# A change to a kernel

A Trainium2 kernel in Tile. Each change is traced through the code before it is run; then its result is given, and at the end why.

## The inputs

From the reference program:

~~~python
D_MODEL = 1024
BATCH = 1
SEQ = 256
DEPTH = 2
CONV_DIM = 512
CONV_WIDTH = 3
RET_HEADS = 4
RET_HEAD_DIM = 128
RET_DIM = RET_HEADS * RET_HEAD_DIM
GLA_HEADS = 4
GLA_KEY_HEAD_DIM = 64
GLA_VAL_HEAD_DIM = 128
GLA_KEY_DIM = GLA_HEADS * GLA_KEY_HEAD_DIM
GLA_VAL_DIM = GLA_HEADS * GLA_VAL_HEAD_DIM
GLA_GATE_RANK = 16
GLA_GATE_TAU = 16.0
N_BRANCHES = 3
CHUNK = 64
D_FF = (((8 * D_MODEL + 2) // 3 + 255) // 256) * 256
ROPE_BASE = 10000.0
EPS = 1e-6
IN_COLS = 3 * CONV_DIM + 4 * RET_DIM + 2 * GLA_KEY_DIM + 2 * GLA_VAL_DIM + GLA_GATE_RANK + N_BRANCHES * D_MODEL
GRID_W = 64
CTX_LEN = 256
CONV_K = 31
MLSTM_HEADS = 4
MLSTM_DIM = 1024
MLSTM_HEAD_DIM = MLSTM_DIM // MLSTM_HEADS
MLSTM_CHUNK = 64
M_INIT = -1e30
ATTN_HEADS = 8
ATTN_KV_HEADS = 2
ATTN_GROUP = ATTN_HEADS // ATTN_KV_HEADS
ATTN_HEAD_DIM = 64
ATTN_DIM = ATTN_HEADS * ATTN_HEAD_DIM
KV_DIM = ATTN_KV_HEADS * ATTN_HEAD_DIM
Q_BLOCK = 128
ROPE_THETA = 10000.0
D_FF_2 = 2816
FFN_CONV_K = 3
N_BRANCH = 3
def setup_inputs(seed=0):
    out = dict(first_inputs(seed))
    for name, value in second_inputs(seed + 1).items():
        if name != "x":
            out[name + "_2"] = value
    return out
def setup_inputs(seed=0):
    import zlib
    import numpy as np
    out = dict(_drawn_inputs(seed))
    spreads = {}
    factors = {'ada_b_2': 4.141,
     'norm1_w_2': 8.0,
     'norm2_w_2': 8.0,
     'branch_gate_b_2': 8.0,
     'conv_dw_b_2': 8.0,
     'conv_ln_w_2': 8.0,
     'conv_ln_b_2': 8.0,
     'mlstm_norm_w_2': 8.0,
     'q_norm_w_2': 8.0,
     'k_norm_w_2': 8.0,
     'ffn_conv_b_2': 8.0}
    for name, (base, spread) in spreads.items():
        noise = np.random.default_rng([zlib.crc32(name.encode()), seed]).standard_normal(out[name].shape)
        drawn = base * np.exp(spread * noise) if base else spread * noise
        out[name] = jnp.asarray(drawn.astype(out[name].dtype))
    for name, factor in factors.items():
        out[name] = (out[name] * factor).astype(out[name].dtype)
    return out
~~~

## The kernel

This version passes the check below. Parts that the changes do not touch are left out, as marked.

~~~python
import math
from contextlib import ExitStack
import numpy as np
import concourse.bass as bass
from concourse import mybir
F32 = mybir.dt.float32
F32R = mybir.dt.float32r
I32 = mybir.dt.int32
U8 = mybir.dt.uint8
AF = mybir.ActivationFunctionType
ALU = mybir.AluOpType
AX = mybir.AxisListType
# ... lines 13 to 37 left out
class Vectors:
    def __init__(self):
        self.at, self.cols, self.n = {}, [], 0
    def add(self, name, a):
# ... lines 42 to 46 left out
        self.cols.append(a)
    def array(self):
        return np.ascontiguousarray(np.concatenate(self.cols, 0).T)
# ... lines 50 to 69 left out
class Kern:
    TEMPS = set(
        "acc sq xw r2 mn ab E ql kl on yt cu cy ang kk k1 x1 gm ga fc ft dp lns ct cg qn kd pT pr pre lf F m nA mh adr fc s1".split()
# ... lines 73 to 76 left out
    def __init__(self, tc, d, vec, stream, ada_stream, taps=None, parts=("b1", "b2")):
# ... lines 78 to 86 left out
        self.lanes = {"norm": [], "ret": [], "gla": [], "conv": [], "attn": [], "mlstm": []}
# ... lines 88 to 90 left out
    def nm(self, s):
        self.uid += 1
        return f"{s}{self.uid}"
    def u(self, name, dt=F32, n=512):
        if name in self.TEMPS:
            t = self.p_t.tile([128, 512], dt, tag="t", name=self.nm(name))
        else:
            t = self.p_u.tile([128, 512], dt, tag="u", name=self.nm(name))
        return t if n == 512 else t[:, 0:n]
    def uh(self, name, dt=F32):
        t = self.halves.pop((name, dt), None)
        if t is not None:
            return t[:, 256:512]
        t = self.halves[name, dt] = self.u(name, dt)
        return t[:, 0:256]
    def un(self, name, n, dt=F32):
        return self.u(name, dt) if n == 512 else self.uh(name, dt)
    def bu(self, name, dt=F32):
        return self.p_p.tile([128, 512], dt, tag="mp", name=self.nm(name))
    def hu(self, name, dt=F32R):
        return self.p_h.tile([128, 512], dt, tag="h", name=self.nm(name))
    def sm(self, name, n=16):
        return self.p_s.tile([128, 16], F32, tag="s", name=self.nm(name))[:, 0:n]
    def mm(self, name):
        return self.p_ps.tile([128, 512], F32, tag="mm", name=self.nm(name))
    def aux(self, name):
        return self.p_aux.tile([128, 512], F32, tag="aux", name=self.nm(name))
    def pv(self, name):
        return self.p_pv.tile([128, 512], F32, tag="pv", name=self.nm(name))
# ... lines 120 to 122 left out
    def cols(self, name):
# ... lines 124 to 128 left out
    def load(self, at, n, stream="stream"):
        with self.tc.high_priority(offset=self.PRE_DMA):
            raw = self.p_w.tile([128, 1024], F32, tag="raw", name=self.nm("raw"), bufs=self.RAW)[:, 0:n]
            self.nc.sync.dma_start(raw, self.d[stream][at : at + 128 * n].rearrange("(p n) -> p n", p=128))
        return raw
    def halve(self, raw, n):
        nc = self.nc
        with self.tc.high_priority(offset=self.PRE_SPLIT):
            hi = self.p_w.tile([128, 1024], F32R, tag="whi", name=self.nm("whi"))[:, 0:n]
            lo = self.p_w.tile([128, 1024], F32R, tag="wlo", name=self.nm("wlo"))[:, 0:n]
            nc.scalar.activation(hi, raw, AF.Copy)
            nc.vector.tensor_tensor(out=lo, in0=raw, in1=hi.bitcast(F32), op=ALU.subtract)
# ... lines 141 to 166 left out
        V = self.nc.vector
# ... lines 168 to 174 left out
    def squares(self, srcs, one=True):
        nc = self.nc
        sqs = []
        for j, s in enumerate(srcs):
            sq = self.u("sq")
            nc.scalar.activation(sq.rearrange("p (a t) -> p a t", a=2), s, AF.Square)
            sqs.append(sq)
            if j == 1:
                nc.gpsimd.tensor_tensor(out=sqs[0], in0=sqs[0], in1=sq, op=ALU.add)
            if j == 2 or one and j == 3:
                nc.vector.tensor_tensor(out=sq, in0=sqs[0 if j == 2 else 2], in1=sq, op=ALU.add)
            if j == 3 if one else j == 2:
                nc.vector.tensor_tensor(out=sq[:, 0:256], in0=sq[:, 0:256], in1=sq[:, 256:512], op=ALU.add)
        if one:
            return [sq[:, 0:256]]
        return [sqs[2][:, 0:256], sqs[3][:, 0:256], sqs[3][:, 256:512]]
    def rs_cols(self, parts, mean_ones):
        nc = self.nc
        V = nc.vector
        ps = self.aux("st")
        for i, p in enumerate(parts):
            for tt in range(2):
                nc.tensor.matmul(ps[:, 2 * tt : 2 * tt + 2], p[:, tt * 128 : (tt + 1) * 128], mean_ones, start=i + tt == 0, stop=i == len(parts) - 1 and tt == 1)
        return self.rs_diags(ps[:, 0:4:2])
    def rs_pair(self, x, scale):
        V = self.nc.vector
        h, y, t = self.sm("ms", 2), self.sm("rs", 2), self.sm("rst", 2)
        V.tensor_scalar(h, x, -0.5 * scale, -0.5 * EPS, ALU.mult, ALU.add)
        V.tensor_scalar(y.bitcast(I32), h.bitcast(I32), -0.5, float(0x5F3759DF - 0x40000000 - 0x400000), ALU.mult, ALU.add)
        for _ in range(3):
            for tt in range(2):
                c = slice(tt, tt + 1)
                V.scalar_tensor_tensor(t[:, c], y[:, c], h[:, c], y[:, c], ALU.mult, ALU.mult)
            V.scalar_tensor_tensor(y, t, 1.5, y, ALU.add, ALU.mult)
        return y
    def rs_diags(self, x):
        y = self.rs_pair(x, 1.0)
        dg = [self.dgt(), self.dgt()]
        for tt in range(2):
            self.nc.vector.tensor_scalar(dg[tt], self.ident, y[:, tt : tt + 1], None, ALU.mult)
        return dg
    def spread(self, dg):
        ps = self.aux("rsb")
        for t in range(2):
            self.nc.tensor.matmul(ps[:, t * 128 : (t + 1) * 128], self.ones, dg[t], start=True, stop=True)
        return ps[:, 0:256]
    def setup(self, es):
        tc, nc, d = self.tc, self.nc, self.d
        MS = bass.MemoryType
        self.PRE_DMA, self.PRE_SPLIT, self.PRE_NORM = 600, 150, 300
        self.p_c = es.enter_context(tc.tile_pool(name="pc", bufs=1))
        self.p_w = es.enter_context(tc.tile_pool(name="pw", bufs=3))
        self.p_s = es.enter_context(tc.tile_pool(name="psm", bufs=14))
        self.p_h = es.enter_context(tc.tile_pool(name="ph", bufs=12))
        self.p_u = es.enter_context(tc.tile_pool(name="pu", bufs=22))
        self.p_t = es.enter_context(tc.tile_pool(name="pt", bufs=7))
        self.p_g = es.enter_context(tc.tile_pool(name="pg", bufs=6))
        pool = lambda n, b: es.enter_context(tc.tile_pool(name=n, bufs=b))
        self.p_k = pool("pk", 1)
        self.p_v = pool("pv", 5)
        self.p_kc = pool("pkc", 4)
        self.p_p = pool("pp", 4)
        self.p_z = pool("pz", 2)
        self.p_g2 = pool("pg2", 2)
        self.p_ps = es.enter_context(tc.tile_pool(name="pps", bufs=3, space=MS.PSUM))
        self.p_aux = es.enter_context(tc.tile_pool(name="paux", bufs=3, space=MS.PSUM))
        self.p_pv = es.enter_context(tc.tile_pool(name="ppv", bufs=2, space=MS.PSUM))
        c = self.p_c
        self.xc = c.tile([128, 8, 512], F32, name="xc")
        self.vecs = c.tile([128, self.vec.n], F32, name="vecs")
        self.c2 = c.tile([128, 16], F32, name="c2")
        with tc.high_priority(offset=5000):
            nc.sync.dma_start(self.vecs[:, 0:8], d["vecs"][:, 0:8])
            for j in range(4):
                nc.sync.dma_start(self.x_pair(j), d["xT"][256 * j : 256 * j + 256].rearrange("(k p) t -> p k t", p=128))
        nc.scalar.dma_start(self.c2, d["c2"])
        nc.scalar.dma_start(self.vecs[:, 8:], d["vecs"][:, 8:])
        self.mats = c.tile([128, 128], F32, name="mats")
        nc.scalar.dma_start(self.mats, d["ident"])
        self.ident = self.mats
        self.one256 = c.tile([128, 256], F32, name="one256")
        nc.gpsimd.memset(self.one256, 1.0)
        self.ones = self.one256[:, 0:128]
        self.m1024 = c.tile([128, 2], F32, name="m1024")
        nc.gpsimd.memset(self.m1024, 1.0 / 1024)
        self.modc = c.tile([128, 8, 46], F32, name="modc")
        nc.gpsimd.memset(self.modc, 0.0)
        self.pick = c.tile([128, 16], F32, name="pick")
        nc.vector.tensor_reduce(self.pick, self.ident.rearrange("p (j r) -> p r j", j=4)[:, 0:16], AX.X, ALU.add)
        self.mods = c.tile([128, 2, 48, 2], F32, name="mods")
    def ada_prep(self):
        nc = self.nc
        c2 = self.c2.rearrange("p (s k) -> p k s", s=2)
        th = self.sm("cth", 16).rearrange("p (k s) -> p k s", s=2)
        nc.scalar.activation(th, c2, AF.Tanh, scale=0.5)
        nc.vector.scalar_tensor_tensor(th, th, 1.0, c2, ALU.add, ALU.mult)
        nc.vector.tensor_scalar(self.modc[:, :, 14:16], th, 0.5, None, ALU.mult)
    def ada_steps(self):
        nc = self.nc
        for ph in range(4):
            l, g0, ng = ph // 2, ph % 2 * 8, 8 - ph % 2 * 4
            ps = self.pv("ada")
            for i in range(ng):
                for q in range(2):
                    raws = [self.load(self.ada_stream.add("ada_w_2", l, (2 * q + r) * 256, 2, (g0 + i) * 512, 512), 1024, "ada_stream") for r in range(2)]
# ... lines 280 to 285 left out
            nc.scalar.activation(row, ps, AF.Copy)
# ... lines 287 to 290 left out
            b = self.cols(f"ada_b{l}")[:, 4 * g0 : 4 * (g0 + ng)].rearrange("p (g n) -> p g n", n=4)
            out = self.mods[:, l, 4 * g0 : 4 * (g0 + ng)].rearrange("p (g n) s -> p g n s", n=4)
            p4 = pt[:, 0:64].rearrange("p (n g s) -> p g n s", n=4, s=2)[:, 0:ng]
            nc.vector.tensor_tensor(out=out, in0=p4, in1=b[:, :, :, None].to_broadcast([128, ng, 4, 2]), op=ALU.add)
# ... lines 295 to 306 left out
    def b1_setup(self):
        kc = lambda: self.p_kc.tile([128, 512], F32, tag="kc", name=self.nm("kc"))
        self.rmask = [kc(), kc()]
        self.gmask = self.p_g2.tile([128, 8, 128], U8, tag="Am", name=self.nm("Am"))
# ... lines 311 to 323 left out
    def b1_tables(self):
        nc, d = self.nc, self.d
        pi_ = self.u("posi", I32, n=256)
        nc.scalar.dma_start(pi_, d["positions"].to_broadcast([128, 256]))
        V = nc.vector
# ... lines 329 to 336 left out
        def rnd(dst, src, scale):
            V.tensor_scalar(dst, src, scale, MAGIC, ALU.mult, ALU.add)
            V.tensor_scalar(dst, dst, MAGIC, None, ALU.subtract)
# ... lines 340 to 342 left out
        A = _bits(big, 5, 9)
# ... lines 344 to 377 left out
    def b1_norm(self, wname):
        A, V = self.nc.scalar, self.nc.vector
        st = {}
        hl = [(self.u("xh", F32R), self.u("xl", F32R)) for _ in range(4)]
        with self.tc.high_priority(offset=self.PRE_NORM):
            for j, (hi, lo) in enumerate(hl):
                for a in range(2):
                    sl, k = slice(a * 256, a * 256 + 256), 2 * j + a
                    A.activation(hi[:, sl], self.xc[:, k, 0:256], AF.Copy, scale=self.col(wname, k))
        with self.soon():
            for j, (hi, lo) in enumerate(hl):
                for a in range(2):
                    sl, k = slice(a * 256, a * 256 + 256), 2 * j + a
                    V.scalar_tensor_tensor(lo[:, sl], self.xc[:, k, 0:256], self.col(wname, k), hi[:, sl].bitcast(F32), ALU.mult, ALU.subtract)
        self.later("norm", self.b1_norm_rest(wname, st))
        return (*self.pairs(hl), st)
    def b1_norm_rest(self, wname, st):
        A, V = self.nc.scalar, self.nc.vector
# ... lines 396 to 403 left out
        for j in range(4):
            t = self.u("xw")
            for a in range(2):
                A.activation(t[:, a * 256 : a * 256 + 256], self.xc[:, 2 * j + a, 0:256], AF.Copy, scale=self.col(wname, 2 * j + a))
# ... lines 408 to 410 left out
        with self.tc.high_priority(offset=self.PRE_NORM):
            rs = self.spread(dg)
            st["rs"] = self.u("rsc", n=256)
            A.activation(st["rs"], rs, AF.Copy)
            for j in range(4):
                v3 = xw[j].rearrange("p (a t) -> p a t", a=2)
                V.tensor_tensor(out=v3, in0=rs[:, None, :].to_broadcast([128, 2, 256]), in1=v3, op=ALU.mult)
                A.activation(hl[j][0], xw[j], AF.Copy)
            for j in range(4):
                V.tensor_tensor(out=hl[j][1], in0=xw[j], in1=hl[j][0].bitcast(F32), op=ALU.subtract)
        st["HL"] = self.pairs(hl)
        yield
    def scaled(self, out, ps, st, by=1.0):
        rs = st["rs"][:, None, :].to_broadcast([128, 2, 256])
        v3 = lambda t: t.rearrange("p (a t) -> p a t", a=2)
        self.nc.vector.scalar_tensor_tensor(v3(out), v3(ps), by, rs, ALU.mult, ALU.mult)
    def b1_post(self, wname, proj):
        nc = self.nc
        A, V, G = nc.scalar, nc.vector, nc.gpsimd
        ms = []
        def pairs():
            for j in range(4):
                ps = proj(j)
                t = self.gu("mo")
                with self.tc.high_priority(offset=self.PRE_NORM):
                    yield ps.rearrange("p (a t) -> p a t", a=2)
                    for a in range(2):
                        A.activation(t[:, a * 256 : a * 256 + 256], ps[:, a * 256 : a * 256 + 256], AF.Copy, scale=self.col(wname, 2 * j + a))
# ... lines 439 to 444 left out
        mult = lambda j: V.tensor_tensor(out=ms[j], in0=rs[:, None, :].to_broadcast([128, 2, 256]), in1=ms[j], op=ALU.mult)
        add = lambda e, j: e.tensor_tensor(out=self.x_pair(j), in0=ms[j], in1=self.x_pair(j), op=ALU.add)
        with self.tc.high_priority(offset=self.PRE_NORM):
            mult(0)
            mult(1)
            add(G, 1)
            add(V, 0)
            mult(2)
            add(G, 2)
            mult(3)
            add(V, 3)
    def hl(self, src, name, scale=None, new=None):
        nc = self.nc
        hi, lo = [(new or self.u)(name + x, F32R) for x in "hl"]
        if scale is None:
            nc.scalar.activation(hi, src, AF.Copy)
            nc.vector.tensor_tensor(out=lo, in0=src, in1=hi.bitcast(F32), op=ALU.subtract)
        else:
            nc.scalar.activation(hi, src, AF.Copy, scale=scale)
            nc.vector.scalar_tensor_tensor(lo, src, scale, hi.bitcast(F32), ALU.mult, ALU.subtract)
# ... lines 465 to 505 left out
    def b1_layer(self, l, ahead):
        nc = self.nc
        V, A, G, T = nc.vector, nc.scalar, nc.gpsimd, nc.tensor
# ... lines 509 to 523 left out
        V.tensor_tensor(out=ga[0:16], in0=pa[0:16, 0:256], in1=st["rs"][0:16], op=ALU.mult)
        self.later("gla", self.gla_decay(l, ga, gla))
        self.scaled(gla["q"], pq, st, 0.125)
        self.scaled(gla["k"], pk, st)
        self.later("gla", self.gla_scores(gla))
        if l == 0:
            self.b1_tables()
            self.ada_prep()
            for i in range(2):
                for nm in ("ret_gn_w", "gla_gn_w"):
                    c = self.cols(f"{nm}{i}")
                    V.tensor_scalar(c, c, 0.5, None, ALU.mult)
        gv = []
        for g in range(2):
            ps = self.b1_tok(l, GV + 256 * g, H, L)
            t = self.u("gv")
            A.activation(t, ps, AF.Copy)
            gv.append(t)
        rot = {}
        for nm, c0 in (("q", RQ), ("k", RK)):
            for g in range(2):
# ... lines 545 to 547 left out
                bc = lambda t, lo=0, hi=128: t[lo:hi, None, :].to_broadcast([hi - lo, 2, 256])
# ... lines 549 to 552 left out
                G.tensor_tensor(out=t1, in0=t1, in1=t2, op=ALU.add)
                rot[nm, g] = t1
        rv = []
        for g in range(2):
            ps = self.b1_tok(l, RV + 256 * g, H, L)
            t = self.u("rv")
            A.activation(t, ps, AF.Copy)
            rv.append(t)
        yB, yC = [], []
        self.later("ret", self.ret_scores(rot, gla))
        sgr = [self.silu_gate(self.b1_pairT(l, RG + 256 * g, H, L)) for g in range(2)]
        self.later("ret", self.ret_out(l, gla, rv, sgr, yB))
        sgg = [self.silu_gate(self.b1_pairT(l, GR + 256 * g, H, L)) for g in range(2)]
        self.later("gla", self.gla_out(l, gla, gv, sgg, yC))
        yA = []
        for g in range(2):
            ps = self.b1_pairT(l, CU + 256 * g, H, L)
            cu = self.u("cu")
            A.activation(cu, ps, AF.Copy)
            ps = self.b1_pairT(l, CC + 256 * g, H, L)
            z = self.p_z.tile([128, 2, 288], F32, tag="z", name=self.nm("z"))
            G.memset(z[:, :, 0:2], 0.0)
# ... lines 575 to 591 left out
        def branch(b, j, y, gt):
# ... lines 593 to 600 left out
            if macc[j] is None:
                macc[j] = gt
            else:
                (V if b == 2 else G).tensor_tensor(out=macc[j], in0=macc[j], in1=gt, op=ALU.add)
# ... lines 605 to 615 left out
        for j in range(4):
# ... lines 617 to 620 left out
            A.activation(hi, macc[j], AF.Copy, scale=0.5)
            V.scalar_tensor_tensor(lo, macc[j], 0.5, hi.bitcast(F32), ALU.mult, ALU.subtract)
# ... lines 623 to 658 left out
    def gla_decay(self, l, ga, gla):
        nc = self.nc
        V, A, T = nc.vector, nc.scalar, nc.tensor
# ... lines 662 to 670 left out
        A.activation(ab, ab, AF.Exp, scale=-1.0)
        A.activation(ab, ab, AF.Ln, bias=1.0)
        V.tensor_tensor(out=mn, in0=mn, in1=ab, op=ALU.subtract)
# ... lines 674 to 679 left out
    def gla_scores(self, gla):
        nc = self.nc
        V, A, G, T = nc.vector, nc.scalar, nc.gpsimd, nc.tensor
# ... lines 683 to 687 left out
        for i, h in enumerate(lv):
            if h is None:
                q, k = gq, gk
            else:
# ... lines 692 to 695 left out
                V.tensor_tensor(out=e4, in0=c4, in1=c4[:, :, h - 1 : h].to_broadcast([128, 2 * n, 2 * h]), op=ALU.subtract)
# ... lines 697 to 700 left out
                G.tensor_tensor(out=k, in0=gk, in1=e, op=ALU.mult)
# ... lines 702 to 710 left out
            else:
# ... lines 712 to 716 left out
                for par, (_, ps) in enumerate(par2):
                    for jt in range(2):
                        dst = S[jt].rearrange("p (a b t) -> p a b t", a=2, b=2)[:, :, par, :]
                        src = ps[:, jt * 256 : jt * 256 + 256].rearrange("p (a t) -> p a t", a=2)
                        if h is None:
                            V.tensor_tensor(out=dst, in0=src, in1=self.ident[:, None, :].to_broadcast([128, 2, 128]), op=ALU.mult)
                        else:
                            V.copy_predicated(dst, self.gmask[:, i, None, :].to_broadcast([128, 2, 128]), src)
            yield
    def gn_finish(self, o_tok, wname, sg, center, name, res):
        nc = self.nc
        V, A, T = nc.vector, nc.scalar, nc.tensor
        on = []
        for tt in range(2):
# ... lines 731 to 733 left out
            if center:
# ... lines 735 to 737 left out
                V.tensor_tensor(out=c3, in0=o3, in1=mu[:, :, None].to_broadcast([128, 4, 128]), op=ALU.subtract)
            else:
                A.activation(c, o_tok[tt], AF.Copy)
# ... lines 741 to 747 left out
            V.tensor_tensor(out=c3, in0=c3, in1=y[:, :, None].to_broadcast([128, 4, 128]), op=ALU.mult)
# ... lines 749 to 751 left out
        for g in range(2):
            ps = self.aux("ot")
            for a in range(2):
                for tt in range(2):
                    T.transpose(ps[:, a * 256 + tt * 128 : a * 256 + tt * 128 + 128], on[tt][:, (2 * g + a) * 128 : (2 * g + a) * 128 + 128], self.ident)
# ... lines 757 to 759 left out
            for a in range(2):
                sl = slice(a * 256, a * 256 + 256)
                w = self.col(wname, 2 * g + a)
                A.activation(hi[:, sl], t[:, sl], AF.Copy, scale=w)
                V.scalar_tensor_tensor(lo[:, sl], t[:, sl], w, hi[:, sl].bitcast(F32), ALU.mult, ALU.subtract)
            res.append((hi, lo))
            yield
    def ret_scores(self, rot, st):
        nc = self.nc
        V, T = nc.vector, nc.tensor
# ... lines 770 to 782 left out
    def ret_out(self, l, st, rv, sgr, out):
        T = self.nc.tensor
        P = st["P"]
        o = [self.pv("ro"), self.pv("ro")]
        for tt in range(2):
            for h in range(4):
                vs = rv[h // 2]
                va = lambda jt: vs[:, jt * 256 + (h % 2) * 128 : jt * 256 + (h % 2) * 128 + 128]
                ps = o[tt][:, h * 128 : h * 128 + 128]
                T.matmul(ps, P[h][:, tt * 128 : tt * 128 + 128], va(0), start=True, stop=tt == 0)
                if tt:
                    T.matmul(ps, P[h][:, 256:384], va(1), start=False, stop=True)
        yield
        yield from self.gn_finish(o, f"ret_gn_w{l}", sgr, True, "yb", out)
    def gla_out(self, l, st, gv, sgg, out):
        T = self.nc.tensor
        S, S01 = st["S"], st["S01"]
        o = [self.pv("go"), self.pv("go")]
        for tt in range(2):
            for h in range(4):
                vs = gv[h // 2]
                va = lambda jt: vs[:, jt * 256 + (h % 2) * 128 : jt * 256 + (h % 2) * 128 + 128]
                ps = o[tt][:, h * 128 : h * 128 + 128]
                if tt == 0:
                    T.matmul(ps, S[0][:, h * 128 : h * 128 + 128], va(0), start=True, stop=True)
                else:
                    T.matmul(ps, S01[:, h * 128 : h * 128 + 128], va(0), start=True, stop=False)
                    T.matmul(ps, S[1][:, h * 128 : h * 128 + 128], va(1), start=False, stop=True)
        yield
        yield from self.gn_finish(o, f"gla_gn_w{l}", sgg, False, "yc", out)
    def tick(self):
        self.now += 1
        for lane in self.lanes.values():
            while lane:
                try:
                    next(lane[0])
                    break
                except StopIteration:
                    lane.pop(0)
    def drain(self, lane):
        for g in self.lanes[lane]:
            for _ in g:
                self.now += 1
        self.lanes[lane] = []
    def until(self, now):
        while self.now < now:
            yield
    def later(self, lane, g):
        self.lanes[lane].append(g)
    def b2_setup(self):
        nc, d, p = self.nc, self.d, self.p_c
        self.sel = p.tile([16, 2, 36], F32, name="sel")
# ... lines 835 to 840 stand in the diff
        self.tabs = p.tile([128, 2, 2, 2, 64], F32, name="tabs")
        self.m1 = p.tile([128, 2, 2, 8], F32, name="m1")
        self.hb = p.tile([128, 24], F32, name="hb")
        self.ctx = {}
    def b2_prep(self, l):
        nc = self.nc
        V = nc.vector
        for i, (w, sc) in enumerate((("norm1", 8), ("norm2", 32))):
            for s in range(2):
                V.scalar_tensor_tensor(self.m1[:, i, s, :], self.mods[:, l, sc : sc + 8, s], 1.0, self.cols(f"{w}{l}"), ALU.add, ALU.mult)
        V.tensor_scalar(self.hb, self.cols(f"branch_gate_b{l}"), 0.5, None, ALU.mult)
        small = self.u("E")
        nc.scalar.dma_start(small[:, 0:508], self.d["prep"][:, l])
        rope = small[:, 0:256].rearrange("p (c t d) -> p c t d", c=2, t=2)
        for i in range(2):
            w = small[:, 256 + 64 * i : 320 + 64 * i]
            V.tensor_tensor(out=self.tabs[:, i, 0], in0=rope[:, 0], in1=w[:, None, :].to_broadcast([128, 2, 64]), op=ALU.mult)
            for a, b in ((0, 32), (32, 0)):
                V.tensor_tensor(out=self.tabs[:, i, 1, :, a : a + 32], in0=rope[:, 1, :, a : a + 32], in1=w[:, None, b : b + 32].to_broadcast([128, 2, 32]), op=ALU.mult)
        V.tensor_scalar(self.tabs[:, 0], self.tabs[:, 0], 0.125, None, ALU.mult)
        k = lambda tag, n: self.p_k.tile([128, n], F32, tag=tag, name=self.nm(tag))
        self.hw = k("hw", 124)
        V.tensor_scalar(self.hw, small[:, 384:508], 0.5, None, ALU.mult)
        self.hn = k("hn", 8)
        V.tensor_scalar(self.hn, self.cols(f"mlstm_norm{l}"), 0.5, None, ALU.mult)
        wr = k("wr", 128)
        V.tensor_scalar(wr[:, 0:64], small[:, 256:320], 0.125, None, ALU.mult)
        V.tensor_copy(wr[:, 64:128], small[:, 320:384])
        self.wrow = [wr[:, 0:64], wr[:, 64:128]]
    def b2_norm(self, key, l, i, s, at=(4, 6), both=False):
        nc = self.nc
        V, A = nc.vector, nc.scalar
        c = slice(s * 256, s * 256 + 256)
        part = self.squares([self.xc[:, 2 * j : 2 * j + 2, c] for j in range(4)])
        now = self.now
        yield from self.until(now + at[0])
        dg = self.rs_cols(part, self.m1024)
        xw = []
        for j in range(4):
            t = self.u("xw")
            for a in range(2):
                k = 2 * j + a
                A.activation(t[:, a * 256 : a * 256 + 256], self.xc[:, k, c], AF.Copy, scale=self.m1[:, i, s, k : k + 1])
            xw.append(t)
        yield from self.until(now + at[1])
        rs = self.spread(dg)
        if not both:
            H, L = self.pairs([(self.hu("hh"), self.hu("hl")) for _ in range(4)])
        else:
            if self.shared is None:
                kc = lambda: self.p_kc.tile([128, 512], F32R, tag="kc", name=self.nm("kc"))
# ... lines 892 to 895 left out
        for j in range(4):
            v3 = xw[j].rearrange("p (a t) -> p a t", a=2)
            V.tensor_tensor(out=v3, in0=rs[:, None, :].to_broadcast([128, 2, 256]), in1=v3, op=ALU.mult)
            for a in range(2):
                A.activation(H[2 * j + a], xw[j][:, a * 256 : a * 256 + 256], AF.Identity, bias=b(2 * j + a))
        for k in range(8):
            x = xw[k // 2][:, k % 2 * 256 : k % 2 * 256 + 256]
            V.scalar_tensor_tensor(L[k], x, b(k), H[k].bitcast(F32), ALU.add, ALU.subtract)
# ... lines 904 to 923 left out
    def conv_tail(self, l, z, out):
        nc = self.nc
        V, A, G, T = nc.vector, nc.scalar, nc.gpsimd, nc.tensor
        dw = []
        for g in range(2):
            d0, d1 = self.u("dw"), self.u("dv")
            for a in range(2):
# ... lines 931 to 935 left out
                A.activation(d1[:, sl], src(CD), AF.Copy, scale=w(CD))
                for t in range(1, CD):
                    V.scalar_tensor_tensor(d0[:, sl], src(t), w(t), d0[:, sl], ALU.mult, ALU.add)
                    q = CD + t
                    if q < CK:
                        p = self.uh("dp")
                        A.activation(p, src(q), AF.Copy, scale=w(q))
                        G.tensor_tensor(out=d1[:, sl], in0=d1[:, sl], in1=p, op=ALU.add)
# ... lines 944 to 948 left out
        G.tensor_tensor(out=s, in0=dw[0], in1=dw[1], op=ALU.add)
        V.tensor_tensor(out=s[:, 0:256], in0=s[:, 0:256], in1=s[:, 256:512], op=ALU.add)
# ... lines 951 to 955 left out
        b3 = lambda t: t[:, None, 0:256].to_broadcast([128, 2, 256])
# ... lines 957 to 978 left out
    def conv_branch(self, l, H, L, out):
        nc = self.nc
        zs = []
        for g in range(2):
# ... lines 983 to 986 left out
            z = self.p_z.tile([128, 2, 288], F32, tag="z", name=self.nm("z"))
# ... lines 988 to 992 left out
        self.later("conv", self.conv_tail(l, zs, out))
    def attn_sums(self, src3, nh, m):
        A, V = self.nc.scalar, self.nc.vector
        a4 = lambda t: t[:, 0 : 2 * nh * 64].rearrange("p (s h d) -> p s h d", s=2, h=nh)
        q, sq = self.u("qn"), self.u("sq")
        A.activation(a4(q), src3, AF.Copy)
# ... lines 999 to 1006 left out
    def attn_heads(self, i, q, y, nh, s):
        V, G = self.nc.vector, self.nc.gpsimd
        a4 = lambda t: t[:, 0 : 2 * nh * 64].rearrange("p (s h d) -> p s h d", s=2, h=nh)
        a3 = lambda t: t[:, 0 : 2 * nh * 64].rearrange("p (h d) -> p h d", d=64)
        V.tensor_tensor(out=a3(q), in0=a3(q), in1=y[:, :, None].to_broadcast([128, 2 * nh, 64]), op=ALU.mult)
        if s == 1:
            G.tensor_tensor(out=a3(q), in0=a3(q), in1=self.wrow[i][:, None, :].to_broadcast([128, 2 * nh, 64]), op=ALU.mult)
            return
        r = self.u("sq")
        tb = lambda cs, lo, hi: self.tabs[:, i, cs, :, None, lo:hi].to_broadcast([128, 2, nh, hi - lo])
        G.tensor_tensor(out=a4(r)[:, :, :, 0:32], in0=a4(q)[:, :, :, 32:64], in1=tb(1, 0, 32), op=ALU.mult)
        G.tensor_tensor(out=a4(r)[:, :, :, 32:64], in0=a4(q)[:, :, :, 0:32], in1=tb(1, 32, 64), op=ALU.mult)
        V.tensor_tensor(out=a4(q), in0=a4(q), in1=tb(0, 0, 64), op=ALU.mult)
        V.tensor_tensor(out=a4(q), in0=a4(q), in1=a4(r), op=ALU.add)
    def attn_keys(self, l, s, H, L):
        nc = self.nc
        A, G, T = nc.scalar, nc.gpsimd, nc.tensor
# ... lines 1024 to 1026 left out
        vt = self.p_g2.tile([128, 256], F32, tag="vt", name=self.nm("vt"))
        kT = self.p_g2.tile([128, 512], F32, tag="kT", name=self.nm("kT"))
        A.activation(vt.rearrange("p (s c) -> p s c", s=2), b3[:, :, 128:256], AF.Copy)
# ... lines 1030 to 1035 left out
        for r in range(2):
            G.tensor_copy(kd.rearrange("p (s h r d) -> p s h r d", s=2, h=2, r=2)[:, :, :, r, :], k4)
        def turn(now):
            yield from self.until(now + 6)
            pt = self.aux("kt")
            for h in range(2):
                for t in range(2):
                    T.transpose(pt[:, h * 256 + t * 128 : h * 256 + t * 128 + 128], kd[:, (t * 2 + h) * 128 : (t * 2 + h) * 128 + 128], self.ident)
            A.activation(kT, pt, AF.Copy)
            yield
        self.later("attn", turn(self.now))
        return kT, vt
    def attn_queries(self, l, s, H, L):
        nc = self.nc
        A, T = nc.scalar, nc.tensor
        c0 = 1024 + 3072 + 1024 + 16
        qT = [self.u("qT"), self.u("qT")]
        def turn(g, q, now):
            yield from self.until(now + 7)
            pt = self.aux("qt")
            for t in range(2):
                for i in range(2):
                    T.transpose(pt[:, (t * 2 + i) * 128 : (t * 2 + i) * 128 + 128], q[:, t * 256 + i * 128 : t * 256 + i * 128 + 128], self.ident)
            for t in range(2):
                A.activation(qT[t][:, g * 256 : g * 256 + 256], pt[:, t * 256 : t * 256 + 256], AF.Copy)
# ... lines 1061 to 1071 left out
        for g in range(2):
            self.later("attn", turn(g, qs[g], self.now))
        return qT
    def attention(self, qT, kv, out):
        nc = self.nc
        V, A, T = nc.vector, nc.scalar, nc.tensor
        nk = 2 * len(kv)
        for i2 in range(2):
            hi, lo = self.u("ath", F32R), self.u("atl", F32R)
            for i in (2 * i2, 2 * i2 + 1):
                c = i // 2
                pT = [[self.u("pT") for _ in kv] for _ in range(2)]
                def turn(r, t, p):
                    pt = self.aux("pt")
                    for k in range(nk):
                        T.transpose(pt[:, k * 128 : k * 128 + 128], p[:, k * 128 : k * 128 + 128], self.ident)
                    for b in range(len(kv)):
                        A.activation(pT[r][b].rearrange("p (k s t) -> p k s t", k=2, s=2)[:, :, t, :], pt[:, b * 256 : b * 256 + 256].rearrange("p (k t) -> p k t", k=2), AF.Copy)
                before = []
                for t in range(2):
                    sc = [(slice(64 * r, 64 * r + 64), self.aux("sc")) for r in range(2)]
                    for b, (kT, _) in enumerate(kv):
                        for pr, ps in sc:
                            T.matmul(ps[:, b * 256 : b * 256 + 256], qT[t][pr, i * 128 : i * 128 + 128], kT[pr, c * 256 : c * 256 + 256], start=True, stop=True)
                    for r, (_, ps) in enumerate(sc):
                        mx = self.sm("mx", 4)
                        p = self.u("pr")
                        with self.soon():
                            V.tensor_reduce(mx[:, 0:1], ps[:, 0 : nk * 128], AX.X, ALU.max, negate=True)
                            A.activation(p[:, 0 : nk * 128], ps[:, 0 : nk * 128], AF.Exp, bias=mx[:, 0:1], accum_out=mx[:, 1:2])
                            V.reciprocal(mx[:, 2:3], mx[:, 1:2])
                            A.activation(p[:, 0 : nk * 128], p[:, 0 : nk * 128], AF.Copy, scale=mx[:, 2:3])
                        before.append((r, t, p))
                        if len(before) > 2:
                            turn(*before.pop(0))
                        yield
                for b in before:
                    turn(*b)
                    yield
                po = self.aux("po")
                for r in range(2):
                    for k in range(nk):
                        vt = kv[k // 2][1]
                        T.matmul(po[64 * r : 64 * r + 64, 0:256], vt[:, (k % 2) * 128 + 64 * c : (k % 2) * 128 + 64 * c + 64], pT[r][k // 2][:, (k % 2) * 256 : (k % 2) * 256 + 256], start=k == 0, stop=k == nk - 1)
                sl = slice((i % 2) * 256, (i % 2) * 256 + 256)
                A.activation(hi[:, sl], po[:, 0:256], AF.Copy)
                V.tensor_tensor(out=lo[:, sl], in0=po[:, 0:256], in1=hi[:, sl].bitcast(F32), op=ALU.subtract)
            out.append((hi, lo))
    def soon(self):
        return self.tc.high_priority(offset=self.PRE_SPLIT)
    def dgt(self):
        return self.p_s.tile([128, 128], F32, tag="dg", name=self.nm("dg"), bufs=4)
    def mlstm_gates(self, l, s, H, L, need_rows):
        w = self.chunk("w_in_2", l, 0, 8, 1024 + 3072 + 1024, 16)
        pg = self.aux("mg")
        self.mmT(pg[0:16, 0:256], w, H, L, cs=slice(0, 16))
        pre = self.uh("pre")
# ... lines 1129 to 1138 stand in the diff
        T.matmul(pif[0:36, 0:256], self.sel[:, 0], pre[0:16], start=True, stop=True)
        T.matmul(pif[0:36, 256:512], self.sel[:, 1], pre[0:16], start=True, stop=True)
        pi_, pf = pif[0:36, 0:256], pif[0:36, 256:512]
        lf, ab = self.uh("lf")[0:36], self.uh("lf")[0:36]
        A.activation(ab, pf, AF.Abs)
        V.tensor_scalar(lf, pf, 0.0, None, ALU.min)
# ... lines 1145 to 1151 stand in the diff
        old = self.ctx.get("carry") if s == 0 else None
        carry = self.p_g2.tile([128, 16], F32, tag="carry", name=self.nm("carry"))
        def scan(dst, src, op1, init, col):
            o = self.one1
            i0 = init if old is None else old[fw, col : col + 1]
            i1 = init if old is None else old[bw, col : col + 1]
            V.tensor_tensor_scan(dst[fw], o[fw], src[fw], i0, ALU.mult, op1)
            V.tensor_tensor_scan(dst[bw][:, ::-1], o[bw], src[bw][:, ::-1], i1, ALU.mult, op1)
            if s == 1:
                V.tensor_copy(carry[fw, col : col + 1], dst[fw, 255:256])
                V.tensor_copy(carry[bw, col : col + 1], dst[bw, 0:1])
        scan(F, lf, ALU.add, 0.0, 0)
        V.tensor_tensor(out=a, in0=pi_, in1=F, op=ALU.subtract)
# ... lines 1165 to 1179 stand in the diff
        V.tensor_copy(cols[:, 0:72], pt[:, 0:72])
        yield
    def mlstm_kv(self, l, s, h, H, L):
        nc = self.nc
        A = nc.scalar
        ps = self.b2_pairT(l, 2048 + h * 256, H, L)
        k = self.p_kc.tile([128, 512], F32, tag="kc", name=self.nm("kc")) if s else self.u("mk")
        A.activation(k, ps, AF.Copy, scale=1.0 / 16)
        ps = self.b2_tok(l, 3072 + h * 256, H, L)
        v = self.p_v.tile([128, 2, 258], F32, tag="v", name=self.nm("v"))
        nc.gpsimd.memset(v[:, :, 256:257], 1.0)
        A.activation(v[:, :, 0:256], ps.rearrange("p (s c) -> p s c", s=2), AF.Copy)
        return k, v
    def mlstm_qo(self, l, h, H, L):
        nc = self.nc
        ps = self.b2_pairT(l, 1024 + h * 256, H, L)
        q = self.u("mq")
        nc.vector.tensor_copy(q, ps)
        ps = self.b2_pairT(l, 4096 + h * 256, H, L)
        og = self.u("mo")
        nc.scalar.activation(og, ps, AF.Tanh, scale=0.5)
        return q, og
    def mlstm_scan(self, h, q, og, own, rows, other, out):
        nc = self.nc
        V, A, T = nc.vector, nc.scalar, nc.tensor
# ... lines 1205 to 1211 stand in the diff
        P = []
        for k, v, cols in sets:
            diag = cols is own[2]
            ps = self.aux("ms")
            for j in range(2):
                for i in range(2):
                    T.matmul(ps[:, j * 256 : j * 256 + 256], k[:, i * 256 + j * 128 : i * 256 + j * 128 + 128], q[:, i * 256 : i * 256 + 256], start=i == 0, stop=i == 1)
            P.append([])
            for dr in range(2):
                p = self.bu("mp")
                P[-1].append(p)
                for j in range(2):
                    aj = cols[:, j * 36 + dr * 32 + h : j * 36 + dr * 32 + h + 1]
                    at = j * 256
                    src = nA[:, dr * 256 : dr * 256 + 256]
                    if not diag:
                        A.activation(p[:, at : at + 256], src, AF.Exp, bias=aj)
                        continue
                    b = slice(j * 128, j * 128 + 128)
                    pd = p[:, at + j * 128 : at + j * 128 + 128]
                    V.tensor_tensor(out=pd, in0=src[:, b], in1=self.cmask[:, dr], op=ALU.add)
                    if j == dr:
                        o = slice((1 - j) * 128, (1 - j) * 128 + 128)
                        po = p[:, at + (1 - j) * 128 : at + (1 - j) * 128 + 128]
                        A.activation(po, src[:, o], AF.Exp, bias=aj)
                        A.activation(pd, pd, AF.Exp, bias=aj)
                        V.tensor_tensor(out=p[:, at : at + 256], in0=p[:, at : at + 256], in1=ps[:, at : at + 256], op=ALU.mult)
                    else:
                        A.activation(pd, pd, AF.Exp, bias=aj)
                        V.tensor_tensor(out=pd, in0=pd, in1=ps[:, at + j * 128 : at + j * 128 + 128], op=ALU.mult)
                if not diag:
                    V.tensor_tensor(out=p, in0=p, in1=ps, op=ALU.mult)
                yield
        hs, ss = [], self.sm("mss", 2)
        for t in range(2):
            sc = self.sm("md", 8)
            pv = [self.pv("pv"), self.pv("pv")]
            for dr in range(2):
                todo = []
                for x, (k, v, cols) in enumerate(sets):
                    for j in range(2):
                        if cols is own[2] and ((dr == 0 and j > t) or (dr == 1 and j < t)):
                            continue
                        todo.append((P[x][dr][:, j * 256 + t * 128 : j * 256 + t * 128 + 128], v[:, j, 0:257]))
                for q_, (a, b) in enumerate(todo):
                    T.matmul(pv[dr][:, 0:257], a, b, start=q_ == 0, stop=q_ == len(todo) - 1)
                with self.soon():
                    den = pv[dr][:, 256:257]
                    V.tensor_scalar(sc[:, dr : dr + 1], den, -1.0, None, ALU.mult)
                    V.scalar_tensor_tensor(sc[:, 2 + dr : 3 + dr], den, 1.0, sc[:, dr : dr + 1], ALU.mult, ALU.max)
                    e = 72 + t * 36 + dr * 32 + h
                    V.tensor_scalar(sc[:, 2 + dr : 3 + dr], sc[:, 2 + dr : 3 + dr], own[2][:, e : e + 1], None, ALU.max)
            hh, junk = self.uh("mh"), self.uh("mh")
            with self.soon():
                V.reciprocal(sc[:, 4:6], sc[:, 2:4])
                A.activation(hh, pv[0][:, 0:256], AF.Copy, scale=sc[:, 4:5])
# ... lines 1268 to 1271 left out
        with self.soon():
            y = self.rs_pair(ss, 1.0 / 256)
            for t in range(2):
                A.activation(hs[t], hs[t], AF.Copy, scale=y[:, t : t + 1])
# ... lines 1276 to 1278 left out
        for i in range(2):
            for t in range(2):
                T.transpose(ps[:, i * 256 + t * 128 : i * 256 + t * 128 + 128], hs[t][:, i * 128 : i * 128 + 128], self.ident)
        V.scalar_tensor_tensor(og, og, 1.0, ps, ALU.add, ALU.mult)
        hi, lo = self.u("myh", F32R), self.u("myl", F32R)
        for i in range(2):
            sl = slice(i * 256, i * 256 + 256)
            w = self.hn[:, 2 * h + i : 2 * h + i + 1]
            A.activation(hi[:, sl], og[:, sl], AF.Copy, scale=w)
            V.scalar_tensor_tensor(lo[:, sl], og[:, sl], w, hi[:, sl].bitcast(F32), ALU.mult, ALU.subtract)
        out.append((hi, lo))
    def gu(self, name, dt=F32):
        return self.p_g.tile([128, 512], dt, tag="g", name=self.nm(name))
    def b2_ctx_last(self, l, H, L, ahead):
        cols, _ = self.mlstm_gates(l, 1, H, L, False)
        c = self.ctx
        c["attn"] = self.attn_keys(l, 1, H, L)
        c["mlstm"] = []
        for h in range(4):
            if h == 2:
                ahead()
            c["mlstm"].append((*self.mlstm_kv(l, 1, h, H, L), cols))
    def b2_mixer(self, l, s, H, L, ahead):
        nc = self.nc
        V, A, G = nc.vector, nc.scalar, nc.gpsimd
        GT = 1024 + 3072 + 1024 + 16 + 512 + 256
        c = self.ctx
        gc, rows = self.mlstm_gates(l, s, H, L, True)
        yconv, yatt, ym = [], [], []
        if s:
            c["mlstm"] = []
        def head(h):
# ... lines 1311 to 1313 left out
            if s:
                c["mlstm"].append(own)
            self.later("mlstm", self.mlstm_scan(h, q, og, own, rows, None if s else c["mlstm"][h], ym))
# ... lines 1317 to 1325 left out
        def branch(j, y, name, g):
            ps = self.b2_pairT(l, 256 * j, *self.pairs(y), name)
            V.scalar_tensor_tensor(g, g, 1.0, ps, ALU.add, ALU.mult)
            if macc[j] is None:
                macc[j] = g
            else:
                (V if "attn" in name else G).tensor_tensor(out=macc[j], in0=macc[j], in1=g, op=ALU.add)
# ... lines 1333 to 1339 left out
        self.later("attn", self.attention(qT, [kv] if s else [c["attn"], kv], yatt))
        def merge(b, lane, y, name, last=False):
# ... lines 1342 to 1344 left out
            for j in range(4):
# ... lines 1346 to 1348 left out
                if last:
                    hi, lo = self.u("mgh", F32R), self.u("mgl", F32R)
                    A.activation(hi, macc[j], AF.Copy, scale=0.5)
                    V.scalar_tensor_tensor(lo, macc[j], 0.5, hi.bitcast(F32), ALU.mult, ALU.subtract)
                    out.append((hi, lo))
            return out
        merge(1, "mlstm", ym, "w_mlstm_out_2")
# ... lines 1356 to 1366 left out
    def ffn_conv(self, l, f, ps, t, views):
        V, A, G = self.nc.vector, self.nc.scalar, self.nc.gpsimd
        e = self.u("fc")
        for i, v in views:
# ... lines 1371 to 1373 left out
            A.activation(v(e)[..., 0:255], v(ps)[..., 1:256], AF.Copy, scale=w(2))
            G.tensor_tensor(out=v(t)[..., 0:255], in0=v(e)[..., 0:255], in1=v(t)[..., 0:255], op=ALU.add)
    def ffn_gate(self, a, g):
        V, A, G = self.nc.vector, self.nc.scalar, self.nc.gpsimd
        th = self.u("ft")
        A.activation(th, g, AF.Tanh, scale=0.5)
        G.tensor_tensor(out=a, in0=a, in1=g, op=ALU.mult)
# ... lines 1381 to 1397 left out
    def b2_ffn_both(self, l, latent, prep, ahead):
        V = self.nc.vector
# ... lines 1400 to 1420 left out
        def tile(i):
            t = [self.u("fc") for _ in range(2)]
            for f, x in zip((i, 22 + i), t):
                up(f, both, x)
            gate(*t)
        def down(r0, j, s=None):
            ps = [self.mm("dn")]
            if s is None:
# ... lines 1429 to 1432 left out
            sl = both if s is None else parts[s]
            for r, kt in ((0, 4), (4, 4), (8, 3)):
                w = self.chunk("ffn_w_down_2", l, (r0 + r) * 128, kt, j * 256, 256)
                X = act[r0 + r : r0 + r + kt]
                for a in range(2):
                    self.mmT(out[a], w, [x[0][:, sl] for x in X], [x[1][:, sl] for x in X], slice(a * 128, a * 128 + 128), first=r == 0 and (a == 0 or s is None), last=r == 8 and (a == 1 or s is None))
                ticks(1 if s else 2)
            if s is not None:
# ... lines 1441 to 1468 left out
    def b2_start(self):
        self.b2_setup()
        self.b2_prep(0)
        self.later("norm", self.b2_norm("c", 0, 0, 1))
    def b2(self):
        def ahead(*a):
            return lambda: self.later("norm", self.b2_norm(*a))
# ... lines 1476 to 1497 left out
    def run(self, es):
        tc, nc = self.tc, self.nc
        self.setup(es)
        with tc.high_priority(offset=5000):
            nc.scalar.activation(self.sm("warm", 2), self.m1024, AF.Copy)
# ... lines 1503 to 1510 left out
def vectors(i):
# ... lines 1512 to 1515 left out
    def rows(a):
# ... lines 1517 to 1519 left out
    for l in range(2):
# ... lines 1521 to 1532 left out
        v.add(f"mlstm_gate_b{l}", rows(i["mlstm_gate_b_2"][l].reshape(16, 1)))
# ... lines 1534 to 1545 left out
def constants():
    c = {"ident": np.eye(128, dtype=np.float32)}
# ... lines 1548 to 1574 left out
def build(inputs, taps=None, parts=("b1", "b2")):
# ... lines 1576 to 1601 left out
    with tile.TileContext(nc) as tc:
        with ExitStack() as es:
            Kern(tc, d, vec, stream, ada, tp, parts).run(es)
# ... lines 1605 to 1613 left out
~~~

## The check

Each version is built for the chip and then run in the instruction-level simulator with its race detector on. The run must end, and the outputs must be finite and agree with the reference within bounds. A version can fail by a data race, a semaphore race, a deadlock, NaN or inf, wrong values, a read of memory that it has not written, or a refusal by the build. The simulator fills memory that was never written with NaN and refuses most reads of bytes that still belong to an earlier tile. Tile gives a tile its slot at its first write; tiles of one tag take their slots in the order in which the code first writes them, while other ready work may be reordered; a deadlock over slots is found when the kernel is built.

## Change 1, to the kernel above

~~~diff
--- before.py
+++ after.py
@@ -835,6 +835,8 @@
         nc.scalar.dma_start(self.sel, d["sel"])
         self.cmask = p.tile([128, 2, 128], F32, name="cmask")
         nc.scalar.dma_start(self.cmask, d["cmask"])
+        self.twice = p.tile([128, 36], F32R, name="twice")
+        nc.vector.tensor_tensor(out=self.twice, in0=self.ident[:, 0:36], in1=self.ident[:, 64:100], op=ALU.add)
         self.one1 = self.one256[0:36]
         self.m512 = p.tile([128, 2], F32, name="m512")
         nc.gpsimd.memset(self.m512, 1.0 / 512)
@@ -1129,10 +1131,10 @@
         at, _ = self.vec.at[f"mlstm_gate_b{l}"]
         self.nc.scalar.activation(pre[0:16], pg[0:16, 0:256], AF.Identity, bias=self.vecs[0:16, at : at + 1])
         cols = self.p_g2.tile([128, 144], F32, tag="gc", name=self.nm("gc"))
-        Am = self.p_g2.tile([128, 256], F32, tag="Am", name=self.nm("Am"))[0:36]
-        self.later("mlstm", self.mlstm_gate_rows(s, pre, cols, Am, need_rows))
-        return cols, Am
-    def mlstm_gate_rows(self, s, pre, cols, Am, need_rows):
+        rows = self.p_g2.tile([128, 256], F32R, tag="Am", name=self.nm("Am")) if need_rows else None
+        self.later("mlstm", self.mlstm_gate_rows(s, pre, cols, rows))
+        return cols, rows
+    def mlstm_gate_rows(self, s, pre, cols, rows):
         nc = self.nc
         V, A, G, T = nc.vector, nc.scalar, nc.gpsimd, nc.tensor
         pif = self.aux("gi")
@@ -1145,7 +1147,7 @@
         A.activation(ab, ab, AF.Exp, scale=-1.0)
         A.activation(ab, ab, AF.Ln, bias=1.0)
         V.tensor_tensor(out=lf, in0=lf, in1=ab, op=ALU.subtract)
-        F, a, m = self.uh("F")[0:36], self.uh("F")[0:36], self.uh("m")[0:36]
+        F, a, m, Am = self.uh("F")[0:36], self.uh("F")[0:36], self.uh("m")[0:36], self.uh("m")[0:36]
         for t in (F, Am):
             G.memset(t, 0.0)
         fw, bw = slice(0, 4), slice(32, 36)
@@ -1165,15 +1167,18 @@
         scan(Am, a, ALU.max, -1e30, 1)
         if s == 1:
             self.ctx["carry"] = carry
-        if need_rows:
+        if rows is not None:
             V.tensor_tensor(out=m, in0=F, in1=Am, op=ALU.add)
+            G.memset(rows, 0.0)
+            A.activation(rows[0:36], Am, AF.Copy)
+            V.tensor_tensor(out=rows[64:100], in0=Am, in1=rows[0:36].bitcast(F32), op=ALU.subtract)
         yield
         yield
         yield
         pt = self.aux("gt")
         for t in range(2):
             T.transpose(pt[:, t * 36 : t * 36 + 36], a[:, t * 128 : t * 128 + 128], self.ident[0:36, 0:36])
-        if need_rows:
+        if rows is not None:
             for t in range(2):
                 T.transpose(pt[:, 72 + t * 36 : 108 + t * 36], m[:, t * 128 : t * 128 + 128], self.ident[0:36, 0:36])
             A.activation(cols[:, 72:144], pt[:, 72:144], AF.Exp, scale=-1.0)
@@ -1205,7 +1210,7 @@
         pb = self.aux("nA")
         for dr in range(2):
             r = dr * 32 + h
-            T.matmul(pb[:, dr * 256 : dr * 256 + 256], self.ident[0:36, r : r + 1].to_broadcast([36, 128]), rows, start=True, stop=True)
+            T.matmul(pb[:, dr * 256 : dr * 256 + 256], self.twice[:, r : r + 1].to_broadcast([128, 128]), rows, start=True, stop=True)
         nA = self.u("nA")
         A.activation(nA, pb, AF.Copy, scale=-1.0)
         sets = ([other] if other else []) + [own]
~~~

### Trace

1. The hunks in order.
 - `b2_setup`: adds `self.twice`, [128, 36] F32R in pool `pc`, written by one VectorE add of two `ident` slices.
 - `mlstm_gates`: the `Am` tag tile of `p_g2` becomes `rows`, all 128 partitions, F32R, made only when `need_rows`.
 - `mlstm_gate_rows`, first part: `Am` becomes a `uh("m")` half in `p_t`.
 - `mlstm_gate_rows`, second part: adds a GpSimd memset of `rows`, a ScalarE copy into partitions 0:36, and a VectorE subtract into 64:100. The later condition is respelled.
 - `mlstm_scan`: the `nA` matmuls go from K=36 F32 to K=128 F32R, reading `twice` and `rows`.

2. `self.twice`: is each column what the matmul needs? `ident[:, 0:36]` has a one at p = r, and `ident[:, 64:100]` has one at p = 64 + r. Their sum has ones at r and r + 64 for column r, and zeros elsewhere. The largest index used is r = 32 + 3 = 35, which lies inside 36 columns. All 128 rows of `ident` come from `nc.scalar.dma_start(self.mats, d["ident"])` in `setup`, which `run` calls first, and Tile orders the add behind that load. Both inputs start at partition 0, so the hang that the Trainium skill describes for VectorE inputs in different quadrants does not apply. The values 0 and 1 are exact in any rounding.

3. Space: `twice` adds 36 × 4 = 144 bytes per partition in a one-buffer pool. `rows` is 256 × 4 = 1024 bytes, equal to the old tile and to `gmask` (8 × 128 × 1). `RAW` and the width of `vecs` are in omitted lines, so the total cannot be formed. The growth is small.

4. The `Am` tag: does the smaller number of tiles break the two-slot rotation? `gmask` takes one slot in branch 1. A `need_rows` call then takes one each; `b2_ctx_last` passes `False` and takes none. A mixer with s = 1 and the following one with s = 0 need two at most. The first write of `rows` is `G.memset(rows, 0.0)`, and its last readers are the four scans of that mixer. Dropping a tile that no scan reads only loosens the rotation. `head` queues `mlstm_scan` on the "mlstm" lane after `mlstm_gate_rows` was queued there, and `tick` advances only `lane[0]`, so the writes precede the reads in program order.

5. The halves: do `m` and `Am` alias anything live? `uh` pops a stored tile or makes one. The tuple calls it twice for "F" and twice for "m". With the entry empty on entry, the first "m" call gives columns 0:256 for `m` and the second gives 256:512 for `Am`, and the entry is gone again. So each invocation consumes one whole tile. Before the change, one "m" call per invocation left a half over for the next one. No other `uh("m")` is among the printed lines.

6. Could the move to `p_t` (7 slots) deadlock? Within the first part the tiles are `pre`, `lf`/`ab`, `F`/`a` and `m`/`Am`: four slots. The "m" tile is now first written by `G.memset(t, 0.0)` for `Am`, right after `F`, instead of at the later add into `m`. Between those two points the printed lines take no other `t` tile. It ends at the two `m` transposes after the three yields, where the old `m` half ended too, and it no longer lives on into the next invocation. When `rows` is `None`, `Am` has its last read at the scan or the `carry` copy, and half `m` is neither written nor read. The demand across yields does not rise for one invocation.

7. Are all of `Am`'s bytes written? `G.memset` covers its 36 partitions, then `scan(Am, a, ALU.max, -1e30, 1)` rewrites 0:4 and 32:36. Partitions 4:32 stay zero. The `carry` copies read `dst[fw]` and `dst[bw]`, which are now in the half; the values are the same. `V.tensor_tensor(out=m, in0=F, in1=Am, ...)` reads one half and writes the other.

8. `rows`: are there NaN bytes under the K=128 contraction? The memset covers 128 × 256. ScalarE then writes 0:36 and VectorE 64:100. So 36:64 and 100:128 are zeros, and 0 × 0 adds nothing. The memset is on GpSimd and its overwriters on ScalarE and VectorE; Tile tracks these write-after-write orders, and the subtract's read of `rows[0:36]` behind the copy.

9. `rows[64:100]` with inputs at 0:36: is the partition move legal? The span is 36 partitions from quadrant boundary 64, ending at 99, below 128. Both inputs start at partition 0. In the Trainium skill's VectorE page an output's start quadrant only affects when an instruction is held. The inputs share a quadrant, so no hang clause arises.

10. Is the memset of an F32R tile accepted? `G.memset` elsewhere in the printed lines goes to F32 tiles; F32R outputs are printed only for ScalarE activation and VectorE ops. The Trainium skill does not say whether a GpSimd memset takes this dtype. Zero is exact in it, and the whole-tile write is needed for the unwritten partitions. This stays open as a build risk, with no printed line against it.

11. The matmul: both operands are F32R, so their dtypes agree. `self.twice[:, r : r + 1].to_broadcast([128, 128])` is K=128, M=128 with step 0 along the columns; the replaced stationary operand also had step 0, but in F32. Whether F32R stationary loads restrict the step is not stated by the Trainium skill. `rows` is K=128, N=256, and the output is [128, 256] in one `aux` bank. For dr = 0 and 1 the outputs fill columns 0:256 and 256:512 with `start=True`; the second start clears bits of the bank but not data, as the Trainium skill's PSUM page states, and neither half accumulates afterwards.

12. Arithmetic: column r gives rows[r] + rows[r + 64] = hi + lo. hi is `Am` rounded to F32R, and lo is the remainder formed against exactly those hi bits through `.bitcast(F32)`. The remaining error is the rounding of lo, a second-order term. Then `A.activation(nA, pb, AF.Copy, scale=-1.0)` gives −Am on every partition, as before. For h = 0, dr = 0, rows 0 and 64 are summed; for h = 3, dr = 1, rows 35 and 99. Both pairs are written. The exponentials still use `a` transposed in full F32, so `a` − `Am` keeps its accuracy, and `m` still comes from unrounded `Am`.

13. The `cols` path: `if rows is not None` matches the old `need_rows` value at each call, because `rows` is `None` exactly when `need_rows` is false. `b2_ctx_last` discards the second return value with `cols, _`, so `None` reaches no matmul.

14. Weighing: data, coverage, lifetimes and ordering all close. The riskiest new access is the K=128 read of `rows`; `G.memset(rows, 0.0)` before the two writes closes it against NaN and stale bytes. What remains is build acceptance of the F32R memset and of the step-0 F32R stationary operand, for which no printed line forces a refusal. The forecast is a pass, with a refusal by the build as the main alternative.

Verdict before the run: it passes the check (chance of passing: 69 in 100).

### Result

The version was refused by the build.

~~~text
AssertionError: memset: ap has dtype dt.float32r, which MEMSET cannot write (the compiler back end fails NEFF generation with NCC_IXCG864, an ISA check); memset a float32 bitcast of the access pattern instead, ap.bitcast(dt.float32), which fills it with the constant's float32 bits (a float32r matmul truncates the low 12 mantissa bits of whatever the tile holds)
  line 910, in b2_pairT: return self.b1_pairT(l, c0, H, L, name)
  line 478, in b1_pairT: self.tick()
  line 818, in tick: next(lane[0])
  line 1172, in mlstm_gate_rows: G.memset(rows, 0.0)
~~~

## Trying a fix

Step 10 left this open: the message refuses `G.memset(rows, 0.0)`, line 1172, because MEMSET cannot write dt.float32r. The repair must zero the same bytes as float32, through `rows.bitcast(F32)`, leaving `rows` F32R for its matmul. No other printed memset has an F32R destination.

~~~diff
--- before.py
+++ after.py
@@ -1170,5 +1170,5 @@
         if rows is not None:
             V.tensor_tensor(out=m, in0=F, in1=Am, op=ALU.add)
-            G.memset(rows, 0.0)
+            G.memset(rows.bitcast(F32), 0.0)
             A.activation(rows[0:36], Am, AF.Copy)
             V.tensor_tensor(out=rows[64:100], in0=Am, in1=rows[0:36].bitcast(F32), op=ALU.subtract)
~~~

The memset now has a float32 destination over the same 128 by 256 words, and zero has the same bits in both dtypes. The printed `hi.bitcast(F32)` shows that a whole tile takes the call. No tile or byte is added. The build may still refuse the F32R stationary operand with step 0, which the first error hid, and the longer life of the halves in `p_t` is untested; a pass is more likely. Chance of passing: 77 in 100.

The patched version was refused by the build.

~~~text
ValueError: Not enough space for pool "pg2" with 9.25 kb per partition, max_allocated=0 in MemoryType.SB. There was 9.09375 kb per partition left
  Pool allocated at kernel.py:232
  line 1616, in kernel: nc, arrays = build(inputs)
  line 1608, in build: with ExitStack() as es:
~~~

### A second try, on top of the first

The first fault is gone: the bitcast memset passes, and a lack of space that it hid now shows. The message gives pool "pg2" 9.25 kb against 9.09375 kb left, 160 bytes short. Two slots each of `gc` 576, `Am` 1024, `carry` 64, `vt` 1024 and `kT` 2048 make 9472 bytes, the 9.25 kb. Step 3 counted `twice` at 144 bytes; at 32-byte padding it takes 160, exactly the shortage, so the old kernel had nothing to spare. A repair must free that. Only columns 0:4 and 32:36 of `twice` are used: 8 columns take 32 bytes. The printed lines use columns 0 and 1 of `carry`, so 8 columns there free 32 bytes in each of two slots. Pool depths stay unchanged.

~~~diff
--- before.py
+++ after.py
@@ -836,6 +836,7 @@
         self.cmask = p.tile([128, 2, 128], F32, name="cmask")
         nc.scalar.dma_start(self.cmask, d["cmask"])
-        self.twice = p.tile([128, 36], F32R, name="twice")
-        nc.vector.tensor_tensor(out=self.twice, in0=self.ident[:, 0:36], in1=self.ident[:, 64:100], op=ALU.add)
+        self.twice = p.tile([128, 2, 4], F32R, name="twice")
+        i4 = self.ident.rearrange("p (j r) -> p j r", j=4)
+        nc.vector.tensor_tensor(out=self.twice, in0=i4[:, 0:2, 0:4], in1=i4[:, 2:4, 0:4], op=ALU.add)
         self.one1 = self.one256[0:36]
         self.m512 = p.tile([128, 2], F32, name="m512")
@@ -1153,5 +1154,5 @@
         fw, bw = slice(0, 4), slice(32, 36)
         old = self.ctx.get("carry") if s == 0 else None
-        carry = self.p_g2.tile([128, 16], F32, tag="carry", name=self.nm("carry"))
+        carry = self.p_g2.tile([128, 8], F32, tag="carry", name=self.nm("carry"))
         def scan(dst, src, op1, init, col):
             o = self.one1
@@ -1210,6 +1211,5 @@
         pb = self.aux("nA")
         for dr in range(2):
-            r = dr * 32 + h
-            T.matmul(pb[:, dr * 256 : dr * 256 + 256], self.twice[:, r : r + 1].to_broadcast([128, 128]), rows, start=True, stop=True)
+            T.matmul(pb[:, dr * 256 : dr * 256 + 256], self.twice[:, dr, h : h + 1].to_broadcast([128, 128]), rows, start=True, stop=True)
         nA = self.u("nA")
         A.activation(nA, pb, AF.Copy, scale=-1.0)
~~~

With 32 bytes for `twice`, 9440 remain for "pg2", which now asks 9408; the 32 spare bytes rest on the 32-byte padding. Element (dr, h) of the view is column 32·dr + h plus column 64 + 32·dr + h, so the same two rows are summed. The message comes from leaving the pools' scope, so the instructions were traced and the F32R matmul was accepted at its call. A slot deadlock or a wrong value could still show, but a pass is more likely. Chance of passing: 82 in 100.

The patched version passed the check.

The run confirms the cure for the check: the build accepts the memset, the pools fit and the outputs agree; it was not run on a chip. The patch gives up nothing of the change, neither the single K=128 F32R matmul per direction nor any pool depth. The shorter `twice` and the shorter `carry` were run only together, so neither is proven alone. The 32-byte padding remains an inference from the sizes.

## Why change 1 failed

The rule that decides the first fault comes from the build's message: a memset may not write a float32r access pattern, but may write a float32 bitcast of it. The F32 dtype of the old `Am` tile protected its memset before the change.

The second fault has its own rule. Tile pools take their bytes per partition whether or not their tiles are live together, and a pool that does not fit is refused when the scope of the pools closes. A one-buffer constant in `pc` therefore leaves less for every SBUF pool opened later, and `pg2` is the last SBUF pool that `setup` opens. `rows` is as large as the tile it replaces, so `twice` alone is the growth; before it, the pools fitted.

On a chip. The build refuses this version, so no program exists and nothing reaches a chip.

The trace in hindsight. Step 10 stopped short. It asked the right question, "Is the memset of an F32R tile accepted?", then left it open and let "Zero is exact in it" and the need for the write stand beside it as if they bore on legality. Exactness of the value says nothing about which output dtypes an instruction takes. Step 14 then forecast a pass because "no printed line forces a refusal".

The printed code gave a hint, though not the rule: the memsets on tiles whose dtype is shown go to F32 tiles, F32R tiles are written only by ScalarE activations and VectorE arithmetic, and VectorE reads F32R data back as `bitcast(F32)`. This memset was the new combination and deserved the most weight, above the contraction cover that step 14 called the riskiest access.

Step 3 went wrong too. It said that the total cannot be formed, yet closed with "The growth is small", and step 14 left space out of what remained. Small growth is no evidence of room; the first try's run showed that there was not enough. Since the matmuls use only eight columns of `twice`, the excess could have been seen in step 2, which named the largest index but not the unused columns between.

The other worry, in step 11, was the step-0 F32R stationary operand. The patched version keeps that step and the check accepts it, so it was no fault.

To carry over. When a change turns a tile from F32 to F32R, check each instruction that writes it for whether it may output that dtype; a memset may not, even for zero, but may write a float32 bitcast of the access pattern. When a change adds a tile and the space total cannot be formed, count the room as an open risk and allocate only the columns that are used.
